# A change to a kernel

A Trainium2 kernel in Tile. Each change is traced through the code before it is run; then its result is given, and at the end why.

## The inputs

From the reference program:

~~~python
D_MODEL = 1024
BATCH = 1
SEQ = 512
DEPTH = 2
GRID_W = 64
CTX_LEN = 256
N_MIXERS = 2
N_ATTN_LAYERS = (DEPTH + N_MIXERS - 1) // N_MIXERS
N_RET_LAYERS = DEPTH // N_MIXERS
HEAD_DIM = 64
N_HEADS = D_MODEL // HEAD_DIM
N_KV_HEADS = N_HEADS // 4
GQA_GROUP = N_HEADS // N_KV_HEADS
WINDOW = 128
ATTN_BLOCK = 128
ATTN_PROJ = (N_HEADS + 2 * N_KV_HEADS) * HEAD_DIM
RET_HEADS = D_MODEL // 256
RET_QK_DIM = D_MODEL // RET_HEADS
RET_V_DIM = 2 * D_MODEL // RET_HEADS
RET_VWIDTH = 2 * D_MODEL
RET_CHUNK = 128
RET_PROJ = 2 * D_MODEL + 2 * RET_VWIDTH
D_FF = -(-8 * D_MODEL // (3 * 256)) * 256
ROPE_BASE = 10000.0
EPS = 1e-6
NEG_INF = -1e30
kernel_name = 'hybrid_swa_sink_retention_dit'
_drawn_inputs = setup_inputs
def setup_inputs(seed: int = 0) -> dict:
    key = jax.random.key(seed)
    ks = jax.random.split(key, 19)
    f32 = jnp.float32
    def nrm(k, shape, scale):
        return jax.random.normal(k, shape, f32) * scale
    gamma = 1.0 - 2.0 ** (-5.0 - np.arange(RET_HEADS))
    decay_init = jnp.asarray(np.log(gamma / (1.0 - gamma)), dtype=f32)
    return {
        'x': nrm(ks[0], (BATCH, SEQ, D_MODEL), 1.0),
        'c': nrm(ks[1], (BATCH, D_MODEL), 1.0),
        'ctx': nrm(ks[2], (BATCH, CTX_LEN, D_MODEL), 1.0),
        'c_ctx': nrm(ks[3], (D_MODEL,), 1.0),
        'ada_w': nrm(ks[4], (DEPTH, D_MODEL, 6 * D_MODEL), 0.5 * D_MODEL ** -0.5),
        'ada_b': nrm(ks[5], (DEPTH, 6 * D_MODEL), 0.02),
        'norm1_g': 1.0 + nrm(ks[6], (DEPTH, D_MODEL), 0.02),
        'norm2_g': 1.0 + nrm(ks[7], (DEPTH, D_MODEL), 0.02),
        'ffn_w_in': nrm(ks[8], (DEPTH, D_MODEL, 2 * D_FF), D_MODEL ** -0.5),
        'ffn_w_out': nrm(ks[9], (DEPTH, D_FF, D_MODEL), D_FF ** -0.5),
        'attn_w_qkv': nrm(ks[10], (N_ATTN_LAYERS, D_MODEL, ATTN_PROJ), D_MODEL ** -0.5),
        'attn_q_norm': 1.0 + nrm(ks[11], (N_ATTN_LAYERS, HEAD_DIM), 0.02),
        'attn_k_norm': 1.0 + nrm(ks[12], (N_ATTN_LAYERS, HEAD_DIM), 0.02),
        'attn_sink': nrm(ks[13], (N_ATTN_LAYERS, N_HEADS), 0.5),
        'attn_w_o': nrm(ks[14], (N_ATTN_LAYERS, N_HEADS * HEAD_DIM, D_MODEL), (N_HEADS * HEAD_DIM) ** -0.5),
        'ret_w_qkvg': nrm(ks[15], (N_RET_LAYERS, D_MODEL, RET_PROJ), D_MODEL ** -0.5),
        'ret_decay_logit': decay_init[None, None, :] + nrm(ks[16], (N_RET_LAYERS, 2, RET_HEADS), 0.01),
        'ret_gn_g': 1.0 + nrm(ks[17], (N_RET_LAYERS, RET_VWIDTH), 0.02),
        'ret_w_o': nrm(ks[18], (N_RET_LAYERS, RET_VWIDTH, D_MODEL), RET_VWIDTH ** -0.5),
    }
def setup_inputs(seed=0):
    import zlib
    import numpy as np
    out = dict(_drawn_inputs(seed))
    spreads = {}
    factors = {'norm1_g': 7.681,
     'norm2_g': 6.412,
     'attn_q_norm': 8.0,
     'attn_k_norm': 8.0,
     'attn_sink': 8.0,
     'ret_gn_g': 8.0}
    for name, (base, spread) in spreads.items():
        noise = np.random.default_rng([zlib.crc32(name.encode()), seed]).standard_normal(out[name].shape)
        drawn = base * np.exp(spread * noise) if base else spread * noise
        out[name] = jnp.asarray(drawn.astype(out[name].dtype))
    for name, factor in factors.items():
        out[name] = (out[name] * factor).astype(out[name].dtype)
    return out
~~~

## The kernel

This version passes the check below. Parts that the changes do not touch are left out, as marked.

~~~python
import math
from contextlib import ExitStack
import concourse.bass as bass
import concourse.tile as tile
from concourse import mybir
from concourse._compat import with_exitstack
F32 = mybir.dt.float32
F32R = mybir.dt.float32r
BF16 = mybir.dt.bfloat16
AF = mybir.ActivationFunctionType
ALU = mybir.AluOpType
P = 128
D = 1024
KT = D // P
SX = 512
SC = 256
# ... lines 17 to 27 left out
HALVES = (slice(0, 256), slice(256, 512))
C_ADAB = 0
# ... lines 30 to 42 left out
def dit_kernel(ctx, tc, xT, cT, crow, small, consts, masks, tabs0, tabs1, jtab, adaQ, adaN, adaT, wst, out):
    nc = tc.nc
    mult, add, sub = ALU.mult, ALU.add, ALU.subtract
    PSUM = bass.MemoryType.PSUM
    NTOK = (SX, SC)
    grid = ctx.enter_context(tc.tile_pool(name="grid", bufs=1, side="right"))
    nc.vector.memset(grid.tile([P, 56], F32, name="off_grid"), 0.0)
    cp = ctx.enter_context(tc.tile_pool(name="cp", bufs=1, reuse_waits="tile"))
    rp = ctx.enter_context(tc.tile_pool(name="rp", bufs=1, reuse_waits="tile"))
    psJ = ctx.enter_context(tc.tile_pool(name="psJ", bufs=1, reuse_waits="tile", space=PSUM))
    def T(pool, cols, tag, bufs, dt=F32):
        return pool.tile([P, cols], dt, tag=tag, bufs=bufs, name=tag)
    def pj(n=512):
        return T(psJ, 512, "pj", 2)[:, :n]
# ... lines 57 to 63 left out
    mods = {(l, s): cp.tile([P, 6, 8], F32, name=f"mod{l}{s}") for l in range(2) for s in range(2)}
# ... lines 65 to 75 left out
    def after(ins, others):
        for o in others:
            tc.add_manual_dep(ins.ins, o.ins.name, order, reason="table set turn")
    def ln_exp_turn():
        pre = nc.scalar.preload_act_table_set("natural_log_exp_and_others")
        after(pre, turn["silu"])
        turn.update(pre=pre, lnexp=[], silu=[])
    def lnexp(*args, **kw):
        ins = nc.scalar.activation(*args, **kw)
        after(ins, [turn["pre"]])
        turn["lnexp"].append(ins)
        return ins
    def silu(out_, in_):
        ins = nc.scalar.activation(out_, in_, AF.Silu)
        after(ins, turn["silu"][:1] or turn["lnexp"])
        turn["silu"].append(ins)
    def fold_gain(l, s, which, d0=0, d1=8):
        g0 = (2 * l + which) * 8
        nc.vector.scalar_tensor_tensor(acol[l, s, which][:, d0:d1], mods[l, s][:, 3 * which + 1, d0:d1], 1.0,
                                       gm2[:, g0 + d0:g0 + d1], add, mult)
    wpos, wsel, ring = [0], [0], []
    def w_raw(pool=None, bufs=2):
        raw = T(pool or rp, 1024, "wraw", bufs)
        nc.sync.dma_start(raw, wst[wpos[0]])
# ... lines 100 to 102 left out
        bufs = own
# ... lines 104 to 109 left out
    def next_w(pool, own=2, raw=None, behind=(), late=()):
        raw = raw or w_raw()
        w = w_parts(pool, own)
        after(split(raw, *w, behind), late)
# ... lines 114 to 129 left out
    def split(t, hi, lo, behind=()):
        after(nc.scalar.copy(hi, t), behind)
        return nc.vector.tensor_tensor(lo, t, hi, op=sub)
    def load_stream(s, engines=(nc.sync, nc.sync)):
# ... lines 134 to 142 left out
        else:
            for k in range(0, KT, 2):
                t = T(rp, 512, "res", 12)
                nc.sync.dma_start(t.rearrange("p (a n) -> p a n", a=2), cT[:, k:k + 2, :])
                res += [t[:, 0:SC], t[:, SC:2 * SC]]
# ... lines 148 to 150 left out
    def t_hn(n):
        return T(rp, 512, "hn", 2)[:, :n]
    def t_y(s):
        return T(rp, NTOK[s], f"y{s}", 1)
    def neg_half_rstd(y, z, tot, count, behind=()):
        after(lnexp(y, tot, AF.Ln, scale=1.0 / count, bias=eps), behind)
        lnexp(y, y, AF.Exp, scale=-0.5)
        ins = nc.scalar.activation(z, y, AF.Square, scale=0.5 / math.sqrt(count))
# ... lines 159 to 162 left out
    def add_square(s, k, t, c=slice(None), eng=nc.vector, tmp=t_sq, fresh=True):
# ... lines 164 to 167 left out
        sq = tmp(NTOK[s])[:, c]
# ... lines 169 to 171 left out
    def rms(s, c=slice(None), bank=pj, behind=()):
# ... lines 173 to 175 left out
        after(nc.tensor.matmul(tot, ones, y, start=True, stop=True), behind)
# ... lines 177 to 182 left out
    def h_tiles(s):
        hi = t_h(s)
        if s == 0:
            return hi, t_h(s)
        return hi[:, 0:SC], hi[:, SC:2 * SC]
    def modulate(l, s, which, k, res, h, c=slice(None), t=None, behind=()):
        y = ssq[s][:, c]
        if t is None:
            t = t_hn(y.shape[1])
        after(nc.vector.scalar_tensor_tensor(t, res[k][:, c], acol[l, s, which][:, k:k + 1], y, mult, mult), behind)
        hi, lo = h[0][:, c], h[1][:, c]
        b = mods[l, s][:, 3 * which, k:k + 1]
        nc.scalar.activation(hi, t, AF.Identity, bias=b)
        return nc.vector.scalar_tensor_tensor(lo, t, b, hi, add, sub)
# ... lines 197 to 202 left out
    def gated_add(s, l, part, d, o, res):
        return nc.vector.scalar_tensor_tensor(res[d], o, mods[l, s][:, part, d:d + 1], res[d], mult, add)
# ... lines 205 to 210 left out
    def ada_tile(l, part, d, streams, cr, behind, room):
# ... lines 212 to 214 left out
        for s in streams:
            junk = T(rp, 1024, "y0", 1, BF16) if l else T(room, 1024, "junk", 1, BF16)
            res.append(nc.vector.tensor_tensor_reduce(junk, w, cr[:, s * 1024:(s + 1) * 1024], 1.0,
                                                      sm_t[:, C_ADAB + l * 48 + j:C_ADAB + l * 48 + j + 1], mult, add,
                                                      mods[l, s][:, part, d:d + 1]))
            after(res[-1], behind)
# ... lines 221 to 235 left out
    after(nc.scalar.preload_act_table_set("silu_and_others"), turn["lnexp"])
    def unit_load(u):
        w = []
        for kk in range(4):
            w.append(T(st_p, 1024, "adan", 8))
            nc.sync.dma_start(w[kk], adaN[u, kk])
        return [t[:, a * 512:(a + 1) * 512] for t in w for a in range(2)]
    def ada_unit(u, w, bank=pT, ccol=ccol):
# ... lines 244 to 251 left out
        def finish():
# ... lines 253 to 255 left out
            for s in range(2):
                nc.vector.tensor_tensor(mods[0, s][:, part, d0:d0 + 4], tv[:, s, :],
# ... lines 258 to 265 left out
    def ada_quarter(q, w, fill):
# ... lines 267 to 281 left out
        bias = sm_t[:, C_ADAB:C_ADAB + 16].rearrange("p (f d) -> p f d", f=2)[:, :, 2 * q:2 * q + 2]
        def columns(s):
            col = mods[0, s][:, 0:2, 2 * q:2 * q + 2]
            nc.vector.tensor_tensor(col, tv[:, s, 0], bias, op=add)
# ... lines 286 to 297 left out
    def load_w(pool, tag, bufs):
        raw.append(T(pool, 1024, tag, bufs))
        nc.sync.dma_start(raw[-1], wst[wpos[0]])
# ... lines 301 to 304 left out
    def split_low():
        i = lows.pop(0)
        nc.vector.tensor_tensor(wkv[i][1], raw[i], wkv[i][0], op=sub)
    lows = [0, 1, 2, 3]
# ... lines 309 to 320 left out
    mtmp = [t_hn(min(4, NM - i) * P) for i in range(0, NM, 4)]
# ... lines 322 to 328 left out
    kvx = [pj(), pj()]
# ... lines 330 to 333 left out
    def squares0(s):
        for k in range(KT):
            add_square(s, k, res0[s][k], tmp=(lambda n: T(st_p, 512, "hs", 3)[:, :n], lambda n: T(st_p, SC, "sc", 2)[:, :n])[s])
# ... lines 337 to 341 left out
    def hidden0(s, *ks, between=()):
        y, ts = ssq[s], []
        for k in ks:
# ... lines 345 to 351 left out
            nc.scalar.activation(h[s][k][0], ts[-1], AF.Identity, bias=mods[0, s][:, 0, k:k + 1])
        for b in between:
            b()
        for k, t in zip(ks, ts):
            nc.vector.scalar_tensor_tensor(h[s][k][1], t, mods[0, s][:, 0, k:k + 1], h[s][k][0], add, sub)
    def keys(s, q):
        for j in range(2):
            o = kvx[j] if s == 0 else kvc[:, j * SC:(j + 1) * SC]
# ... lines 360 to 365 left out
    def values(s, q, tiles=None):
        first = None
        for t in tiles or ((0, 1, 2, 3), (4, 5))[s]:
            tok = slice((t - 4 * s) * P, (t - 4 * s) * P + P)
            o = kvv[t // 2][:, t % 2 * 256:t % 2 * 256 + 256]
            for k in (2 * q, 2 * q + 1):
                cs = slice((k % 4) * 256, (k % 4) * 256 + 256)
                (whi, wlo), (hi, lo) = wkv[2 + q // 2], h[s][k]
                for i, (a, b) in enumerate(((hi, whi), (hi, wlo), (lo, whi))):
# ... lines 375 to 378 left out
    with tc.manual_schedule(engines={mybir.EngineType.PE, mybir.EngineType.DVE, mybir.EngineType.Activation}):
        for n in (SX, SX, SX, SX, 256):
# ... lines 381 to 384 left out
        busy(SX)
# ... lines 386 to 431 left out
    kx, kc = {}, {}
# ... lines 433 to 435 left out
    for a, b, o in zip(kn, ksq, (kvx[0], kvc, kvx[1])):
        nc.scalar.activation(b, o, AF.Square)
        nc.scalar.activation(a, o, AF.Identity, scale=qk_gain[:, 1:2])
# ... lines 439 to 450 left out
    def key_parts(e, src, tag="k", bufs=8):
# ... lines 452 to 456 left out
        nc.vector.tensor_tensor(k1[64:128, :], src, hi_same, op=sub)
        nc.vector.tensor_tensor(k2[0:64, :], src, hi_same, op=sub)
        return k1, k2
    q, stats = {}, {}
    def make_q(j, raw=None):
# ... lines 462 to 464 left out
        else:
            rows = [[T(ap, 656, "pr", PRB, F32R)[:, :512] for _ in range(2)] for _ in range(2)]
            for i, (hi, lo) in enumerate(rows):
                split(raw[:, i * 512:(i + 1) * 512], hi, lo)
# ... lines 469 to 471 left out
        def part(s, k0, k1):
            if k0 == 0:
                o[s] = pj(NTOK[s])
            for k in range(k0, k1):
                mm3(o[s], parts_of(k), h[s][k], k == 0, k == KT - 1)
        def shape(s):
            n = NTOK[s]
            sq, qn = t_sq(n), t_hn(n)
            nc.scalar.activation(qn, o[s], AF.Identity, scale=qk_gain[:, 0:1])
# ... lines 481 to 491 left out
            else:
                qa, qb = qa[:, 0:SC], qa[:, SC:2 * SC]
            nc.scalar.copy(qa[0:64, :], qn[0:64, :])
            nc.scalar.copy(qb[64:128, :], qn[64:128, :])
            nc.vector.tensor_tensor(qa[64:128, :], qn[0:64, :], qa[0:64, :], op=sub)
            nc.vector.tensor_tensor(qb[0:64, :], qn[64:128, :], qb[64:128, :], op=sub)
            q[2 * j, s] = qa
            q[2 * j + 1, s] = qb
        def norms():
            tot = pj(12)
# ... lines 502 to 509 left out
            for e in range(2):
                hd = 2 * j + e
                nc.vector.tensor_scalar(ue[:, e], ue[:, e], nsink[:, hd:hd + 1], -4.0 / HD, op0=mult, op1=mult)
                stats[hd] = qs
# ... lines 514 to 524 left out
    with tc.manual_schedule(engines={mybir.EngineType.PE}):
        after(values(0, 2), [last_key])
# ... lines 527 to 535 left out
        for e in range(2):
            k1, k2 = key_parts(e, kn[1], "kc", 4)
            kc[e], kc[2 + e] = ((k1[:, c], k2[:, c]) for c in HALVES)
# ... lines 539 to 544 left out
    vt = []
    for t in range(6):
        v = T(akv, 256, "v", 6)
        nc.scalar.copy(v, kvv[t // 2][:, t % 2 * 256:t % 2 * 256 + 256])
        vt.append(v)
# ... lines 550 to 555 left out
    class Block:
# ... lines 557 to 562 left out
        def score(self, i):
            g, s, b, n = self.g, self.s, self.b, len(self.keys) * P
            hd, nl = 4 * g + i, len(self.lk) * P
# ... lines 566 to 568 left out
            qt = q[hd, s][:, b * P:(b + 1) * P]
            pt = T(ap, 656, "pr", PRB)[:, :n + 1]
            top = stats[hd][:, 1, c + hd % 2:c + hd % 2 + 1]
            nc.gpsimd.tensor_copy(pt[:, n:n + 1], top)
            lo, x0 = st[:, i % 2:i % 2 + 1], self.lk[0] * P if nl else 0
            if nl == 384:
                runs = [(nl, SC, 5 * P, [(0, SC, kc)]), (0, nl, 2 * P, [(0, nl, kx)])]
            elif nl == 0:
                runs = [(0, SC, 5 * P, [(0, SC, kc)])]
            elif b == 0:
                runs = [(0, n, 3 * P, [(0, nl, kx), (nl, SC, kc)])]
            else:
                runs = [(0, n, 0, [(0, SC, kc), (SC, nl, kx)])]
            for c0, w, m0, parts in runs:
                bank = pS()[:, :w]
                for p0, pw, kk in parts:
                    for r in range(2):
                        keys = kk[g][r] if kk is kc else kk[g][r][:, x0:x0 + pw]
                        nc.tensor.matmul(bank[:, p0:p0 + pw], qt, keys, start=r == 0, stop=r == 1)
                nc.vector.tensor_tensor_reduce(pt[:, c0:c0 + w], bank, mask[:, m0:m0 + w], 1.0, top, add, ALU.min, lo)
                top = lo
# ... lines 590 to 592 left out
            y = stats[hd][:, 0, c:c + 2]
            nc.vector.scalar_tensor_tensor(st[:, 2:4], st[:, 0:2], -1.0, y, mult, mult)
            for e in range(2):
                pt = self.pr[i - 1 + e]
                lnexp(pt, pt, AF.Exp, scale=y[:, e:e + 1], bias=st[:, 2 + e:3 + e], accum_out=st[:, 4 + e:5 + e])
# ... lines 598 to 614 left out
        def output(self):
            g, s, b = self.g, self.s, self.b
            O = pO()[:, :256]
            for ki, (t, tt) in enumerate(zip(self.keys, self.tt)):
                vg = vt[t][:, g * HD:(g + 1) * HD]
# ... lines 620 to 624 left out
            if g == NKV - 1:
# ... lines 626 to 628 left out
                for e in range(2):
                    hi, lo = o_t[s][2 * g + e]
                    cs = slice(b * P, b * P + P)
                    split(O[:, e * P:e * P + P], hi[:, cs], lo[:, cs])
# ... lines 633 to 645 left out
    def splits_o(g, s, bp):
        def head(e):
            def go(behind):
# ... lines 649 to 651 left out
                hi, lo = o_t[s][2 * g + e]
                cs = slice(bp * 256, bp * 256 + 256)
                split(src, hi[:, cs], lo[:, cs], behind)
# ... lines 655 to 667 left out
    after(nc.scalar.activation(t1, dec, AF.Abs), [turn["pre"]])
    lnexp(t1, t1, AF.Exp, scale=-1.0)
# ... lines 670 to 687 left out
    def context_out(d, w):
        o = pj(SC)
# ... lines 690 to 699 left out
    for g in range(NKV):
        final = g == NKV - 1
        for i, (s, b) in enumerate((latent + context, latent + context, mixed, late)[g]):
# ... lines 703 to 706 left out
            if (g, i) >= SPLIT_AT:
                first = len(parts_o) == 18
                for _ in range(PARTS_AT[g, i]):
                    parts_o.pop(0)([copy])
# ... lines 711 to 722 left out
    WIDE = SX + SC
    THIRDS = (slice(0, 384), slice(384, WIDE))
# ... lines 725 to 729 left out
    for d4 in range(0, KT, 4):
# ... lines 731 to 734 left out
        for d in range(d4, d4 + 4):
            o = pj(SX)
# ... lines 737 to 739 left out
            if (0, d) in WO_ADA:
                last_ada = ada_tile(0, *ada_wo.pop(0), (0, 1), cr, [ins], wo_p)
        for d in range(d4, d4 + 4) if d4 else ():
            ins = context_out(d, w[d - d4])
            if d == 4:
                after(last_ada[1], [ins])
# ... lines 746 to 749 left out
    def product(o, a, b, c0, first):
        for k in range(4):
            ws = slice(c0 + k * P, c0 + (k + 1) * P)
            (whi, wlo), (xhi, xlo) = (t[:, ws] for t in b), a(k)
            for i, (p, r) in enumerate(((whi, xhi), (wlo, xhi), (whi, xlo))):
                nc.tensor.matmul(o, p, r, start=first and k + i == 0, stop=k == 3 and i == 2,
                                 skip_group_check=not first)
    def quarter_sums(g, u, behind=()):
        l_, r_ = slice(0, 512), slice(512, 1024)
        after(nc.vector.tensor_tensor(g[:, l_], u[:, l_], g[:, l_], op=sub), behind)
        nc.vector.tensor_tensor(u[:, l_], u[:, r_], u[:, l_], op=sub)
        nc.vector.tensor_tensor(u[:, r_], u[:, r_], g[:, l_], op=sub)
        nc.vector.tensor_tensor(g[:, r_], g[:, r_], u[:, r_], op=sub)
    for s in range(2):
        fold_gain(0, s, 1)
    F = ExitStack()
    psF = F.enter_context(tc.tile_pool(name="psF", bufs=1, reuse_waits="tile", space=PSUM))
    Q = ExitStack()
    hq = Q.enter_context(tc.tile_pool(name="hq", bufs=1, reuse_waits="tile", side="right"))
    fp = F.enter_context(tc.tile_pool(name="fp", bufs=1, reuse_waits="tile"))
    quarter = lambda: T(hq, 768, "aq", 20, F32R)
    parts = lambda t: (t[:, 0:384], t[:, 384:768])
    bank = lambda n: T(psF, 512, n, 2)[:, 0:384]
    fp32 = [T(ep, 2 * WIDE, "act", 5) for _ in range(4)]
    tm = [fp32[k % 4][:, k // 4 * WIDE:(k // 4 + 1) * WIDE] for k in range(KT)]
    A = {(k, 0): parts(T(ep, 768, "aq", 8, F32R)) for k in range(KT)}
    A.update({(k, 1): parts(quarter()) for k in range(KT)})
    def latent_shape():
        h1 = THIRDS[0]
        for k in range(KT):
            t, b, (hi, lo) = tm[k], mods[0, 0][:, 3, k:k + 1], A[k, 0]
            nc.vector.scalar_tensor_tensor(t[:, 0:SX], xr[k], acol[0, 0, 1][:, k:k + 1], ssq[0], mult, mult)
            ins = nc.scalar.activation(hi, t[:, h1], AF.Identity, bias=b)
            end = nc.vector.scalar_tensor_tensor(lo, t[:, h1], b, hi, add, sub)
        return ins, end
    context_shifts = []
# ... lines 786 to 792 stand in the diff
                ins = nc.scalar.activation(t, t, AF.Identity, bias=mods[0, s][:, 3, k:k + 1])
                if s:
                    context_shifts.append(ins)
                else:
                    after(ins, [last_shape])
            split(tm[k][:, THIRDS[1]], *A[k, 1])
    park = T(fp, 2048, "crow", 1)
    def token_sums():
# ... lines 801 to 806 stand in the diff
            nc.vector.tensor_tensor(park[:, k * 384:(k + 1) * 384], t2[:, h1], t1[:, h1], op=sub)
            for n, t in ((1, t2[:, h2]), (3, t1[:, h2]), (2, t1[:, h1])):
                S[n, k] = parts(quarter())
                split(t, *S[n, k])
    def last_sum():
        for k in range(4):
            S[4, k] = parts(quarter())
            split(park[:, k * 384:(k + 1) * 384], *S[4, k])
    S = {}
    operand = {"11": lambda k: A[k, 0], "12": lambda k: A[k + 4, 0], "22": lambda k: A[k + 4, 1],
               **{n: (lambda k, n=n: S[n, k]) for n in (1, 2, 3, 4)}}
    def new_act():
        return T(ep, 2 * WIDE, "act", 5, F32R)
    def finish_half(a, i, t, up):
        nc.vector.tensor_tensor(t, t, up, op=mult)
        c = THIRDS[i]
        return split(t, a[:, c], a[:, c.start + WIDE:c.stop + WIDE])
    def project_half(w, i, tag):
        o = bank(tag)
        project(w, [A[k, i] for k in range(KT)], o)
        return o
    def gate_half(w, i):
        t = t_hn(384)
        silu(t, project_half(w, i, "X"))
        return t
    def plain(w, ts=()):
        a = new_act()
        ts = [*ts, *(gate_half(w[0], i) for i in range(len(ts), 2))]
        for i in range(2):
            finish_half(a, i, ts[i], project_half(w[1], i, "Y"))
        return a
    def first_two(w, w1):
        a, ts = new_act(), []
        for i in range(2):
            X, Y = bank("X"), bank("Y")
# ... lines 842 to 845 left out
            if i == 0:
                for shift in context_shifts:
                    after(shift, turn["silu"][-1:])
# ... lines 849 to 853 left out
    def ada_next(behind):
        if ada_q:
            ada_tile(*ada_q.pop(0), cr, [behind], fp)
    def seven():
        g, u = raw_turn(), raw_turn()
        l_, r_ = slice(0, 512), slice(512, 1024)
        b11 = w_parts(fp, 1)
        split(g, *b11)
        t1 = T(fp, 512, "bhi", 1, F32R), T(fp, 512, "blo", 1, F32R)
        nc.vector.tensor_tensor(g[:, l_], u[:, l_], g[:, l_], op=sub)
        split(g[:, l_], *t1)
        nc.vector.tensor_tensor(g[:, l_], u[:, r_], g[:, l_], op=sub)
        nc.vector.tensor_tensor(g[:, r_], g[:, r_], g[:, l_], op=sub)
        b24 = w_parts(fp, 1)
        half = split(g, *b24)
        nc.vector.tensor_tensor(u[:, l_], u[:, r_], u[:, l_], op=sub)
        b3 = w_parts(fp, 1)
        split(u, *b3)
        if cr:
            ada_next(half)
        X, Y, Z = bank("X"), bank("Y"), bank("Z")
        c11, c12, c22, c21 = t_hn(384), t_hn(384), t_sq(384), t_sq(384)
# ... lines 876 to 894 left out
    streams = ((0, xr, slice(0, SX)), (1, cres, slice(SX, WIDE)))
    ctx_sum = []
    def square_and_stats(s, d, t):
# ... lines 898 to 900 left out
        if d == 1:
            ln_exp_turn()
            rms(0)
            ctx_sum.append(pj(SC))
        for k in ((d - 2,) if 1 < d < KT - 1 else range(KT - 3, KT) if d == KT - 1 else ()):
            sq = t_sq(SC)
            nc.scalar.activation(sq, cres[k], AF.Square)
            nc.tensor.matmul(ctx_sum[0], ones, sq, start=k == 0, stop=k == KT - 1, skip_group_check=True)
    def spare_w(late=()):
        raw, w = w_raw(), (T(fp, 1024, "wraw", 1, F32R), T(fp, 1024, "adaw", 1, F32R))
        after(split(raw, *w), late)
        return w
    def output(acts, final):
# ... lines 914 to 916 left out
        def one(s, res, c, d):
            while len(w) * nd <= d:
                w.append(spare_w() if final and len(w) == 2 else next_w(fp, 1, raw_turn()))
            wd = w[d // nd]
            o = bank("X" if final else "Z")[:, 0:SC] if s else pj()
            for k in range(gsz):
                c0 = k * nd * P + (d % nd) * P
                mm3(o, (wd[0][:, c0:c0 + P], wd[1][:, c0:c0 + P]),
                    (acts[k][:, c], acts[k][:, c.start + WIDE:c.stop + WIDE]), k == 0, k == gsz - 1)
# ... lines 926 to 938 left out
    def unit(u):
# ... lines 940 to 945 left out
        return ada_unit(u, w, pj, columns)
# ... lines 947 to 959 left out
    for gsz in FFN_GROUPS:
        acts = []
        for i in range(gsz):
            if f < PLAIN:
                acts.append(first[f])
                if f == 1:
                    ends.pop(0)()
            else:
# ... lines 968 to 971 left out
                if f == PLAIN:
                    ends.pop(0)()
# ... lines 974 to 976 left out
                    ada_next(end)
            if i == 0 and prev is not None:
                output(prev, False)
            f += 1
        prev = acts
    assert not ada_q
    Q.close()
    H = ExitStack()
    hpool[0] = H.enter_context(tc.tile_pool(name="hR", bufs=1, reuse_waits="tile", side="right"))
    wsel[0] = 0
    output(prev, True)
    F.close()
    E.close()
    for l, s, w in ((1, 0, 0), (1, 1, 0), (1, 0, 1)):
        fold_gain(l, s, w)
    R = ExitStack()
    hS = H.enter_context(tc.tile_pool(name="hS", bufs=1, reuse_waits="tile", side="right"))
    psR = R.enter_context(tc.tile_pool(name="psR", bufs=1, reuse_waits="tile", space=PSUM))
    qw = R.enter_context(tc.tile_pool(name="qw", bufs=1, reuse_waits="tile"))
    qa = R.enter_context(tc.tile_pool(name="qa", bufs=1, reuse_waits="tile"))
    qp = R.enter_context(tc.tile_pool(name="qp", bufs=1, reuse_waits="tile"))
    W4 = lambda n: T(psR, 512, n, 2)
    hpool[1] = qp
    h_sum = [(T(hS, 512, "sA", 16, F32R), T(hS, 512, "sA", 16, F32R)) for _ in range(KT)]
    h_first = [T(hpool[0], 512, "aq", 12, F32R) for _ in range(4)]
    h_rest = [(T(hpool[0], 512, "aq", 12, F32R), T(hpool[0], 512, "aq", 12, F32R)) for _ in range(4)]
    chunk_base = wpos[0]
    def chunk(i, own=False):
        raw = T(qw, 1024, "wx", 4) if own else T(rp, 1024, "wraw", 2)
        nc.sync.dma_start(raw, wst[i])
        return raw
    def split_chunk(raw, behind=()):
# ... lines 1009 to 1015 stand in the diff
        def of(n):
            if isinstance(n, int):
                return lambda k: [a[:, HALVES[n % 2 if n < 3 else n == 3]] for a in sums[2 * k + (n in (2, 3))]]
            return lambda k: first(4 * (n[1] == "2") + k, int(n[0]) - 1)
        return of
    def token_sums(hm, part, sh2, sums, behind=()):
        q1, q2 = HALVES
        shift = mods[1, 0][:, part]
        nc.vector.tensor_tensor(sh2[:, 0:4], shift[:, 0:4], shift[:, 4:8], op=add)
        for k in range(4):
            t1, t2 = hm[k], hm[k + 4]
            after(nc.vector.scalar_tensor_tensor(t2[:, q2], t1[:, q2], sh2[:, k:k + 1], t2[:, q2], add, add), behind)
            nc.vector.tensor_tensor(t1[:, q2], t1[:, q1], t1[:, q2], op=sub)
            nc.vector.scalar_tensor_tensor(t1[:, q1], t2[:, q2], shift[:, k:k + 1], t1[:, q1], sub, sub)
            mid = split(t1, *sums[2 * k + 1])
            nc.vector.scalar_tensor_tensor(t2[:, q1], t2[:, q1], shift[:, k + 4:k + 5], t1[:, q1], add, sub)
            other_sums.append((t2, *sums[2 * k]))
        return mid
    def other_parts():
        while other_sums:
            split(*other_sums.pop(0))
    def first_quarters(k, half):
        if k < 4:
            return h_first[k][:, 0:SC], h_first[k][:, SC:2 * SC]
        return [a[:, HALVES[half]] for a in h_rest[k - 4]]
    quarter_of = operands(first_quarters, h_sum)
    def latent_norm(ks, behind=()):
        b, y = mods[1, 0], ssq[0]
        for k in ks:
            hm.append(t_qk(F32))
            t = hm[k]
            after(nc.vector.scalar_tensor_tensor(t, xr[k], acol[1, 0, 0][:, k:k + 1], y, mult, mult), behind)
            c = HALVES[0] if k < 4 else slice(0, SX)
            hi, lo = first_quarters(k, 0) if k < 4 else h_rest[k - 4]
            nc.scalar.activation(hi, t[:, c], AF.Identity, bias=b[:, 0, k:k + 1])
            nc.vector.scalar_tensor_tensor(lo, t[:, c], b[:, 0, k:k + 1], hi, add, sub)
    h_ctx = []
    def context_norm(behind):
        ssq[1] = t_y(1)
        neg_half_rstd(ssq[1], t_sq(SC), ctx_sum[0], D, behind)
        h, last = norm_mod(1, 1, 0, cres)
        h_ctx.extend(h)
        return last
    def context_half(i):
        return lambda k: h_ctx[4 * i + k]
    def product_q(o, a, w, first):
        for k in range(4):
            xhi, xlo = a(k)
            for e in range(2):
                ws = slice(k * 256 + e * P, k * 256 + e * P + P)
                for i, (p, r) in enumerate(((w[0], xhi), (w[1], xhi), (w[0], xlo))):
                    ins = nc.tensor.matmul(o[:, e * SC:(e + 1) * SC], p[:, ws], r, start=first and k + e + i == 0,
                                           stop=k == 3 and i == 2, skip_group_check=True)
        return ins
    def product_v(os, a, w, first, tiles=(0, 1), by_k=False):
        for t, k in ((t, k) for k in range(4) for t in tiles) if by_k else ((t, k) for t in tiles for k in range(4)):
            tok = slice(t * P, t * P + P)
            whi, wlo = (p[:, k % 2 * 512:k % 2 * 512 + 512] for p in w[k // 2])
            xhi, xlo = (x[:, tok] for x in a(k))
            for i, (p, r) in enumerate(((xhi, whi), (xhi, wlo), (xlo, whi))):
# ... lines 1076 to 1090 stand in the diff
        jt = T(qp, 1152, "rj", 1)
        nc.sync.dma_start(jt, jtab)
        lf, lb = lg[:, hd:hd + 1], lg[:, 4 + hd:5 + hd]
        nlb = dcol[:, 3, hd:hd + 1]
        dx, dcx, dt_ = T(qa, 896, "dx", 1), T(qa, 640, "dcx", 1), t_hn(256)
        after(lnexp(dx[:, 512:896], jt[:, 128:512], AF.Exp, scale=lf), behind)
        lnexp(dx[:, 0:384], jt[:, 0:384], AF.Exp, scale=nlb, bias=dcol[:, 2, hd:hd + 1])
        lnexp(dt_[:, 0:128], jt[:, 640:768], AF.Exp, scale=lf)
        lnexp(dt_[:, 128:256], jt[:, 768:896], AF.Exp, scale=lb)
        nc.vector.tensor_tensor(dt_, dt_, jt[:, 896:1152], op=mult)
        nc.vector.tensor_tensor(dx[:, 384:512], dt_[:, 0:128], dt_[:, 128:256], op=add)
        lnexp(dcx, jt[:, 0:640], AF.Exp, scale=lf, bias=dcol[:, 0, hd:hd + 1])
        sums = []
        for c in (slice(0, 320), slice(320, 640)):
            e = t_hn(320)
            lnexp(e, jt[:, c], AF.Exp, scale=nlb, bias=dcol[:, 1, hd:hd + 1])
            sums.append(nc.vector.tensor_tensor(dcx[:, c], dcx[:, c], e, op=add))
        if hd == 0:
            strip_sums.extend(sums)
        return dx, dcx
    strip_sums = []
    def rope_tables():
        t = T(qp, 1152, "rj", 1)[:, 0:1024]
        nc.sync.dma_start(t.rearrange("p (a n) -> p a n", a=2), tabs1)
        return t[:, 0:512], t[:, 512:1024]
    def first_weights_v(hd):
        return [split_chunk(chunk(chunk_base + 16 * hd + 4 + i)) for i in range(2)]
    def values_first(w, by_k=False):
        Y = [W4("Z"), W4("Z")]
        ins = product_v(Y, quarter_of("11"), w, True, by_k=by_k)
        vt = [T(rp, 512, "res", 12) for _ in range(4)]
        for t in range(2):
            nc.scalar.copy(vt[t], Y[t])
        return w, Y, vt, ins
    def context_values(w):
        c = [pj(), pj()]
        product_v(c, context_half(0), w, True)
        return c
    latent_norm(range(2))
    wsel[0] = 2
    b11 = first_weights_v(0)
    latent_norm(range(2, KT), [last_split[0]])
    b11, Yv, vt, ins = values_first(b11, True)
    normed = context_norm([ins])
    for hd in range(RH):
        bq = chunk_base + 16 * hd
        bv, bg = bq + 4, bq + 8
        def other_values():
            b21 = [split_chunk(chunk(bv + i)) for i in (2, 3)]
            Xv = [W4("X"), W4("X")]
            product_v(Xv, quarter_of("12"), b21, True)
            for t in range(2):
                nc.vector.tensor_tensor(vt[t], vt[t], Xv[t], op=add)
            c = cv if hd else context_values(b11)
            product_v(c, context_half(1), b21, False)
            vt.extend((T(rp, 512, "y0", 1), T(qp, 512, "vc", 1)))
            for t in range(2):
                nc.scalar.copy(vt[4 + t], c[t])
        if hd == 0:
            other_values()
        r11, r21 = chunk(bq), chunk(bq + 1)
        k11, k21 = split_chunk(r11), split_chunk(r21)
        if hd == 0:
            sums = token_sums(hm, 0, T(qp, 64, "sh2", 1), h_sum, [normed])
            dx, dcx = strips(0, [sums])
        cos1, sin1 = rope_tables()
        Y, X, kc = W4("Y"), W4("X"), W4("X")
        kt, qt = [[T(qa, 512, "gate", 4) for _ in range(2)] for _ in range(2)]
        halves = lambda o: enumerate((o[:, 0:SC], o[:, SC:2 * SC]))
        product_q(Y, quarter_of("11"), k11, True)
        for e, o in halves(Y):
            nc.scalar.copy(kt[e][:, HALVES[0]], o)
        product_q(X, quarter_of("12"), k21, True)
        later = [nc.vector.tensor_tensor(kt[e][:, HALVES[0]], kt[e][:, HALVES[0]], o, op=add)
                 for e, o in halves(X)]
# ... lines 1166 to 1175 stand in the diff
        w2 = split_chunk(r11, () if hd else [sums])
        other_parts()
        nc.vector.tensor_tensor(r21, r21, r11, op=sub)
        nc.vector.tensor_tensor(r11, q22, r11, op=sub)
        w1 = split_chunk(r11)
        first = [] if hd else [last_split[0]]
# ... lines 1182 to 1189 stand in the diff
            nc.scalar.copy(qt[e][:, HALVES[0]], o)
        product_q(Y2, quarter_of(1), w1, True)
        for e, o in halves(Y2):
            nc.scalar.copy(qt[e][:, HALVES[1]], o)
        product_q(Y, quarter_of(3), w3, False)
        for e, o in halves(Y):
            nc.vector.tensor_tensor(qt[e][:, HALVES[1]], qt[e][:, HALVES[1]], o, op=add)
        product_q(Y2, quarter_of(4), w22, False)
        for e, o in halves(Y2):
            nc.vector.tensor_tensor(qt[e][:, HALVES[0]], qt[e][:, HALVES[0]], o, op=add)
# ... lines 1200 to 1207 stand in the diff
        for i in range(2):
            g12.append(chunk(bg + i, True))
            g22 = chunk(bg + 2 + i, True)
            v11.append(chunk(bv + i))
# ... lines 1212 to 1223 stand in the diff
            nc.scalar.copy(gate[t], Yv[t])
# ... lines 1225 to 1241 stand in the diff
                khi, klo = kk[i]
                qhi, qlo = qh[i]
                nc.tensor.matmul(so, khi[:, tok], qhi, start=i == 0, stop=False)
                nc.tensor.matmul(so, khi[:, tok], qlo, start=False, stop=False)
                nc.tensor.matmul(so, klo[:, tok], qhi, start=False, stop=i == 1)
            sd = t_hn(SX)
            dec_ap = dx[:, 384 - 128 * mm:896 - 128 * mm] if s == 0 else dcx[:, 128 - 128 * mm:640 - 128 * mm]
            nc.vector.scalar_tensor_tensor(sd, so, 1.0 / 16.0, dec_ap, mult, mult)
            ss = T(qw, 1024, "wx", 4, F32R)
            split(sd, ss[:, 0:512], ss[:, 512:])
            return (v[:, 0:512], v[:, 512:]), (ss[:, 0:512], ss[:, 512:])
        def accumulate(m, v, sc):
            for n in range(4):
                ns = slice(n * P, n * P + P)
                nc.tensor.matmul(ov[n], sc[0][:, ns], v[0], start=m == 0, stop=False)
# ... lines 1257 to 1262 stand in the diff
            accumulate(m - 1, *pend)
            pend = cur
        accumulate(5, *pend)
# ... lines 1266 to 1272 stand in the diff
        last = hd == RH - 1
        product_v(Zg, quarter_of(1), w1, True)
        for t in range(2):
            nc.vector.tensor_tensor(gate[2 + t], gate[2 + t], Zg[t], op=add)
        product_v(Zg, quarter_of(4), w22, False, (0,))
        if hd:
            ln_exp_turn()
        small_t = T(rp, 256, "y1", 1)
        mv = small_t[:, 0:64]
        mean, var = mv[:, 0:8:2], mv[:, 1:8:2]
        r, z = mv[:, 8:12], mv[:, 12:16]
        for n in range(4):
            bst = small_t[:, 64 + 16 * n:70 + 16 * n]
            nc.vector.bn_stats(bst, ov[n])
            nc.vector.bn_aggr(mv[:, 2 * n:2 * n + 2], bst)
        lnexp(r, var, AF.Ln, bias=eps)
        lnexp(r, r, AF.Exp, scale=-0.5)
        nc.vector.tensor_tensor(z, r, r, op=mult)
        nc.vector.scalar_tensor_tensor(z, var, EPS, z, add, mult)
        nc.vector.tensor_scalar(z, z, -0.5, 1.5, op0=mult, op1=add)
        nc.vector.tensor_tensor(r, r, z, op=mult)
        for n in (2, 3, 0, 1):
            nc.vector.tensor_scalar(ov[n], ov[n], mv[:, 2 * n:2 * n + 1], r[:, n:n + 1], op0=sub, op1=mult)
        if not last:
            dx, dcx = strips(hd + 1)
        def gated(n):
            silu(gate[n], gate[n])
            nc.vector.tensor_tensor(gate[n], ov[n], gate[n], op=mult)
        tps, turns = [], []
        yt = [(t_qk(), t_qk()) for _ in range(4)]
        def transposes(i):
            if not tps:
# ... lines 1305 to 1308 left out
        def turned(c):
            for e, (hi, lo) in enumerate(yt):
                gn = sm_t[:, C_GN + hd * 4 + e:C_GN + hd * 4 + e + 1]
                turns.append(nc.scalar.activation(hi[:, c], tps[e][:, c], AF.Identity, scale=gn))
                nc.vector.scalar_tensor_tensor(lo[:, c], tps[e][:, c], gn, hi[:, c], mult, sub)
# ... lines 1314 to 1322 left out
        if not last:
            b11, Yv, vt, ins = values_first(first_weights_v(hd + 1))
            transposes(1)
            transposes(0)
            turned(slice(0, SX))
            cv = context_values(b11)
        wpos[0] = chunk_base + 16 * hd + 12
        w = []
        def out_tile(d, c, tags="XY"):
            while len(w) * 2 <= d:
                w.append(next_w(hpool[0]))
            oo = (W4(tags[d % 2]) if tags[d % 2] != "j" else pj())[:, c]
# ... lines 1335 to 1339 left out
            return nc.vector.scalar_tensor_tensor(xr[d][:, c], oo, mods[1, 0][:, 2, d:d + 1], xr[d][:, c], mult, add)
        if hd < RH - 1:
            for d in range(KT):
                out_tile(d, slice(0, SX))
            continue
        for i in range(4):
            if i < 2:
                raw = w_raw()
                w.append([[T(qp, 512, "hc", 8, F32R) for _ in range(2)] for _ in range(2)])
                for j in range(2):
                    split(raw[:, j * 512:(j + 1) * 512], w[i][0][j], w[i][1][j])
            else:
                w.append((T(rp, 1024, "whi", 2, F32R), T(rp, 1024, "wlo", 2, F32R)))
                split(w_raw(), *w[i], turns[3:4])
        H.close()
        hM, hW, hX = (ctx.enter_context(tc.tile_pool(name=n, bufs=1, reuse_waits="tile", side="right"))
                      for n in ("hM", "hW", "hX"))
        ahead = []
        def first_weights(room, behind=()):
            raw = w_raw()
            hi, lo = room()
            ahead.append((hi, lo))
            after(nc.scalar.copy(hi, raw), behind)
            nc.vector.tensor_tensor(lo, raw, hi, op=sub)
        wx_parts = lambda: (T(qw, 1024, "wx", 4, F32R), T(qw, 1024, "wx", 4, F32R))
        hW_parts = lambda: (T(hW, 1024, "whi", 2, F32R), T(hW, 1024, "wlo", 2, F32R))
        hm = [T(hM, 512, "hm", 8) for _ in range(KT)]
# ... lines 1367 to 1370 left out
        def second_norm(k, c, behind=()):
            return modulate(1, 0, 1, k, xr, hx[k], c, hm[k][:, c], behind)
        ln_exp_turn()
        for i, c in ((0, HALVES[1]), (1, HALVES[0])):
            for d in range(KT):
# ... lines 1376 to 1386 left out
                if i == 1 and d > 3:
                    after(ins, done[d - 4:d - 3])
# ... lines 1389 to 1392 left out
    def second_half(behind):
        norm_end.append(rms(0, HALVES[0], behind=behind))
# ... lines 1395 to 1411 left out
    def finish(go, uo):
        act, t = new_act(), t_hn(SX)
        silu(t, go)
        first_mult.append(nc.vector.tensor_tensor(t, t, uo, op=mult))
        first_end.append(split(t, *act))
# ... lines 1417 to 1430 left out
    def seven():
        g, u = w_raw(fp, 2), w_raw()
        b11 = w_parts(fp, 4)
        b22 = T(hM, 512, "hm", 8, F32R), T(hM, 512, "hm", 8, F32R)
        b14, b32 = w_parts(fp, 4), w_parts(fp, 4)
        split(g, *b11, norm_end)
        split(u[:, 512:1024], *b22, norm_end)
        quarter_sums(g, u, first_end[1:2])
        split(u, *b32, first_adds)
        split(g, *b14, first_adds)
        X, Y, Z = (T(psF, 512, n, 2)[:, 0:SC] for n in "XYZ")
        t, up = t_hn(SX), t_sq(SX)
# ... lines 1443 to 1462 left out
        split(t, *act)
        return act
    def output(acts, final):
# ... lines 1466 to 1468 left out
        for d in range(KT):
            while len(w) * nd <= d:
                w.append(next_w(fp, 4))
            wd = w[d // nd]
            o = pj()
# ... lines 1474 to 1477 left out
            if len(first_adds) < 2:
                first_adds.append(ins)
                after(first_mult[2], [ins])
# ... lines 1481 to 1484 left out
    for gsz in FFN_GROUPS:
        acts = []
        for i in range(gsz):
            if f < 2:
                acts.append(first[f])
            elif f == 2:
                w = [next_w(fp, behind=norm_end) for _ in range(2)]
                token_sums(hm, 3, sh2, sA)
# ... lines 1493 to 1504 left out
def _weight_stream(np, qkv, wo0, ffn_in, ffn_out, qkvg, wo1):
# ... lines 1506 to 1519 left out
    def ffn(w_in, w_out):
        def output(f0, gsz):
            nd = 1024 // (gsz * P)
            rows = w_out[f0 * P:(f0 + gsz) * P].reshape(gsz, P, D).transpose(1, 0, 2)
            for i in range(D // (nd * P)):
                ch.append(rows[:, :, i * nd * P:(i + 1) * nd * P].reshape(P, 1024))
        f0, prev = 0, None
        for gsz in FFN_GROUPS:
            for f in range(f0, f0 + gsz):
                ch.append(_cols(w_in, 128 * f, 128))
                ch.append(_cols(w_in, DFF + 128 * f, 128))
                if f == f0 and prev is not None:
                    output(*prev)
            prev = (f0, gsz)
            f0 += gsz
# ... lines 1535 to 1537 left out
    for hd in range(RH):
        k = qkvg[:, 1024 + 256 * hd:1280 + 256 * hd][:, perm].reshape(2, 4, P, 256).transpose(0, 2, 1, 3)
        q = qkvg[:, 256 * hd:256 * hd + 256][:, perm].reshape(2, 4, P, 256).transpose(0, 2, 1, 3)
        ch += [k[0].reshape(P, 1024), k[1].reshape(P, 1024), q[0].reshape(P, 1024), q[1].reshape(P, 1024)]
        for base in (2048, 4096):
            v = qkvg[:, base + 512 * hd:base + 512 * hd + 512].reshape(4, 2, P, 512).transpose(0, 2, 1, 3)
            ch += [v[i].reshape(P, 1024) for i in range(4)]
        rows = wo1[512 * hd:512 * hd + 512].reshape(4, P, D).transpose(1, 0, 2)
# ... lines 1546 to 1549 left out
def _angles(np, head_dim):
    ax = head_dim // 2
    inv = (np.float32(10000.0) ** (-np.arange(0, ax, 2, dtype=np.float32) / np.float32(ax))).astype(np.float32)
    pos = np.arange(SX)
# ... lines 1554 to 1582 left out
def _layout(np, x, c, ctx, c_ctx, ada_w, ada_b, norm1_g, norm2_g, ffn_w_in, ffn_w_out, attn_w_qkv,
            attn_q_norm, attn_k_norm, attn_sink, attn_w_o, ret_w_qkvg, ret_decay_logit, ret_gn_g, ret_w_o):
    f = np.float32
    xT = np.ascontiguousarray(x[0].T.reshape(KT, P, SX).transpose(1, 0, 2))
    cT = np.ascontiguousarray(ctx[0].T.reshape(KT, P, SC).transpose(1, 0, 2))
# ... lines 1588 to 1605 left out
    wst = _weight_stream(np, attn_w_qkv[0], attn_w_o[0], ffn_w_in, ffn_w_out, ret_w_qkvg[0], ret_w_o[0])
    return dict(xT=xT, cT=cT, crow=crow, small=small, consts=consts, masks=masks, tabs0=tabs0, tabs1=tabs1,
                jtab=jtab, adaQ=adaQ, adaN=adaN, adaT=adaT, wst=wst)
def kernel(**inputs):
# ... lines 1610 to 1619 left out
    args.append(nc.dram_tensor("out_0_dram", (P, KT, SX), F32, kind="ExternalOutput").ap())
# ... lines 1621 to 1624 left out
    return np.ascontiguousarray(y.transpose(1, 0, 2).reshape(D, SX).T)[None]
~~~

## The check

Each version is built for the chip and then run in the instruction-level simulator with its race detector on. The run must end, and the outputs must be finite and agree with the reference within bounds. A version can fail by a data race, a semaphore race, a deadlock, NaN or inf, wrong values, a read of memory that it has not written, or a refusal by the build. The simulator fills memory that was never written with NaN and refuses most reads of bytes that still belong to an earlier tile. Tile gives a tile its slot at its first write; tiles of one tag take their slots in the order in which the code first writes them, while other ready work may be reordered; a deadlock over slots is found when the kernel is built.

## Change 1, to the kernel above

~~~diff
--- before.py
+++ after.py
@@ -786,7 +786,7 @@
     def context_shape(behind):
         rms(1, behind=behind)
         for k in range(KT):
-            for s, c in ((0, slice(0, SX)), (1, slice(SX, WIDE))):
+            for s, c in ((0, slice(384, SX)), (1, slice(SX, WIDE))):
                 t = tm[k][:, c]
                 if s:
                     nc.vector.scalar_tensor_tensor(t, cres[k], acol[0, 1, 1][:, k:k + 1], ssq[1], mult, mult)
@@ -801,6 +801,8 @@
         h1, h2 = THIRDS
         for k in range(4):
             t1, t2 = tm[k], tm[k + 4]
+            for j in (k, k + 4):
+                nc.scalar.activation(tm[j][:, h1], tm[j][:, h1], AF.Identity, bias=mods[0, 0][:, 3, j:j + 1])
             nc.vector.tensor_tensor(t2[:, h2], t1[:, h2], t2[:, h2], op=add)
             nc.vector.tensor_tensor(t1[:, h2], t1[:, h1], t1[:, h2], op=sub)
             nc.vector.tensor_tensor(t1[:, h1], t2[:, h2], t1[:, h1], op=sub)
@@ -1009,7 +1011,7 @@
         w = w_parts(hpool[0])
         last_split[0] = split(raw, *w, behind)
         return w
-    last_split, hm, other_sums = [None], [], []
+    last_split, rope_end, rope_sum, hm, other_sums = [None], [None], [None], [], []
     def t_qk(dt=F32R):
         return T(hpool[0], 512, "qk", 8, dt)
     def operands(first, sums):
@@ -1076,15 +1078,15 @@
                 ins = nc.tensor.matmul(os[t], p, r, start=first and k + i == 0, stop=k == 3 and i == 2,
                                        skip_group_check=by_k or not first)
         return ins
-    def rope_pair(o, cos1, sin1):
+    def rope_pair(o, cos1, sin1, behind=()):
         res = []
         for op, f0, f1 in ((sub, cos1, sin1), (add, sin1, cos1)):
             a, b = t_hn(SX), t_sq(SX)
-            nc.vector.tensor_tensor(a, o[0], f0, op=mult)
-            nc.vector.tensor_tensor(b, o[1], f1, op=mult)
-            nc.vector.tensor_tensor(a, a, b, op=op)
+            after(nc.vector.tensor_tensor(a, o[0], f0, op=mult), behind)
+            after(nc.vector.tensor_tensor(b, o[1], f1, op=mult), behind)
+            rope_sum[0] = nc.vector.tensor_tensor(a, a, b, op=op)
             hi, lo = t_qk(), t_qk()
-            split(a, hi, lo)
+            rope_end[0] = split(a, hi, lo)
             res.append((hi, lo))
         return res
     def strips(hd, behind=()):
@@ -1166,10 +1168,13 @@
         product_q(kc, context_half(0), k11, True)
         product_q(kc, context_half(1), k21, False)
         kch = []
-        for e, o in halves(kc):
-            kk = T(qp, 512, "rkc", 2, F32R)
-            later.append(split(o, kk[:, 0:SC], kk[:, SC:]))
-            kch.append((kk[:, 0:SC], kk[:, SC:]))
+        def context_keys():
+            for e, o in halves(kc):
+                kk = T(qp, 512, "rkc", 2, F32R)
+                after(split(o, kk[:, 0:SC], kk[:, SC:]), [] if hd else rope_end)
+                kch.append((kk[:, 0:SC], kk[:, SC:]))
+        if hd:
+            context_keys()
         q12, q22 = chunk(bq + 2, True), chunk(bq + 3, True)
         nc.vector.tensor_tensor(q12, q22, q12, op=sub)
         nc.vector.tensor_tensor(r11, q12, r11, op=add)
@@ -1182,8 +1187,6 @@
         for ins in later:
             after(ins, first)
         w3, w22, w4 = (split_chunk(r, first) for r in (q12, q22, r21))
-        while strip_sums:
-            after(strip_sums.pop(), [last_split[0]])
         Y2 = W4("Y")
         product_q(Y, quarter_of(2), w2, False)
         for e, o in halves(Y):
@@ -1200,8 +1203,8 @@
         product_q(Y, quarter_of("22"), w4, False)
         for e, o in halves(Y):
             nc.scalar.copy(kt[e][:, HALVES[1]], o)
-        qh = rope_pair(qt, cos1, sin1)
         if hd:
+            qh = rope_pair(qt, cos1, sin1)
             other_values()
         g12, w2, w4 = [], [], []
         v11 = []
@@ -1212,12 +1215,28 @@
             nc.vector.tensor_tensor(g12[i], g22, g12[i], op=sub)
             nc.vector.tensor_tensor(v11[i], g12[i], v11[i], op=add)
             w2.append(split_chunk(v11[i]))
-        w3 = [split_chunk(g) for g in g12]
-        for i in range(2):
-            v21 = chunk(bv + 2 + i, True)
-            nc.vector.tensor_tensor(v21, v21, v11[i], op=sub)
-            w4.append(split_chunk(v21))
+        if hd:
+            w3 = [split_chunk(g) for g in g12]
+            for i in range(2):
+                v21 = chunk(bv + 2 + i, True)
+                nc.vector.tensor_tensor(v21, v21, v11[i], op=sub)
+                w4.append(split_chunk(v21))
+        else:
+            ready, w3, lows = last_split[:], [], []
+            for g in g12:
+                w3.append(split_chunk(g))
+                lows += last_split
+            for i in range(2):
+                nc.scalar.activation(v11[i], v11[i], AF.Identity, scale=-1.0)
+                nc.gpsimd.dma_start(v11[i], wst[bv + 2 + i], accum_op=add)
+            qh = rope_pair(qt, cos1, sin1, ready)
+            for low in lows:
+                after(low, rope_sum)
         kh = rope_pair(kt, cos1, sin1)
+        while strip_sums:
+            after(strip_sums.pop(), rope_end)
+        if hd == 0:
+            context_keys()
         gate = [T(qa, 512, "gate", 4) for _ in range(4)]
         product_v(Yv, quarter_of(2), w2, False)
         for t in range(2):
@@ -1225,17 +1244,20 @@
         product_v(Yv, quarter_of(3), w3, False)
         for t in range(2):
             nc.scalar.copy(gate[2 + t], Yv[t])
+        if hd == 0:
+            w4 = [split_chunk(v, rope_end) for v in v11]
         def last_values(t):
             product_v(Yv, quarter_of("22"), w4, False, (t,))
             nc.scalar.copy(vt[2 + t], Yv[t])
-        last_values(0)
+        if hd:
+            last_values(0)
         ov = [W4("X"), W4("X"), W4("Y"), W4("Y")]
         def scores(m):
             s = 0 if m < 4 else 1
             mm = m - 4 * s
             tok = slice(mm * P, mm * P + P)
             v = T(qw, 1024, "wx", 4, F32R)
-            split(vt[m], v[:, 0:512], v[:, 512:])
+            after(split(vt[m], v[:, 0:512], v[:, 512:]), [] if hd else rope_end)
             so = pj()
             kk = kh if s == 0 else kch
             for i in range(2):
@@ -1257,6 +1279,8 @@
                 nc.tensor.matmul(ov[n], sc[0][:, ns], v[1], start=False, stop=False)
                 nc.tensor.matmul(ov[n], sc[1][:, ns], v[0], start=False, stop=m == 5)
         pend = scores(0)
+        if hd == 0:
+            last_values(0)
         last_values(1)
         for m in range(1, 6):
             cur = scores(m)
@@ -1266,7 +1290,7 @@
         w1 = []
         for i in range(2):
             g, v = chunk(bg + i), chunk(bv + i)
-            nc.vector.tensor_tensor(g, g, v, op=sub)
+            after(nc.vector.tensor_tensor(g, g, v, op=sub), [] if hd else rope_end)
             w1.append(split_chunk(g))
         w22 = [split_chunk(chunk(bg + 2 + i)) for i in range(2)]
         Zg = [W4("Z"), W4("Z")]
~~~

### Trace

1. The hunks in order.
- H1 `context_shape`: the s=0 slice of `tm[k]` shrinks from 0:512 to 384:512.
- H2 first `token_sums`: new in-place ScalarE shift on `tm[j][:, 0:384]`, j = k, k+4.
- H3 new lists `rope_end`, `rope_sum`.
- H4 `rope_pair` takes `behind` and records its last sum and last low part.
- H5 context key splits (PSUM `kc`, tag "X"; tag "rkc") move into `context_keys()`, late for hd 0.
- H6 `strip_sums` edges removed here.
- H7 `qh` rope stays early only for hd > 0.
- H8 hd 0: `w3` splits, negation of `v11[i]`, accumulating GpSimd DMA into `v11[i]` (tag "wraw"), `qh`, manual edges, late `context_keys()`.
- H9 hd 0: `w4` split from `v11`; `last_values(0)` only for hd > 0; edge on the low part of `vt[m]`.
- H10 hd 0: `last_values(0)` after `scores(0)`.
- H11 edge from `g - v` to `rope_end`.

2. H1, H2: does every column get its shift once? `latent_shape` writes `t[:, 0:SX]` unshifted. `context_shape` now shifts 384:512 with `mods[0, 0]` and 512:768 with `mods[0, 1]`. `split(tm[k][:, THIRDS[1]], ...)` reads 384:768, all shifted. k = 0..3 gives j = 0,4; 1,5; 2,6; 3,7, so each `tm[j][:, h1]` is shifted once, before `t1[:, h1]` is read and before `park` reads `t2[:, h1]`. `A[k, 0]` is built from unshifted `t[:, h1]` with bias `b`; those reads precede the new write on the same tile. The call site of `token_sums()` is left out. The values match.

3. H8 arithmetic. Old: `w4 = v21 - v11`. New: `v11[i]` scaled by -1, then `wst[bv + 2 + i]` added, the same chunk the old `chunk(bv + 2 + i, True)` loaded. The Trainium skill, "DMA: Bandwidth & Descriptors", ties accumulation to GpSimd-issued DMAs, and this one is `nc.gpsimd.dma_start`, float32 to float32. It warns that nothing holds the bytes during an accumulate. The neighbours are the earlier reads in `split_chunk(v11[i])`, the negation, and the later split, all on the tile `v11[i]`, which Tile tracks. The result is V21 − v11, as before.

4. Tag "wraw", 2 slots, hd 0. `r11`, `r21` are released after the `w1` and `w4` splits. `v11[0]`, `v11[1]` take both slots and now live until `w4 = [split_chunk(v, rope_end) ...]`. Does another "wraw" tile come in between? `g12`, `g22` use `own=True` ("wx"). The next printed plain `chunk` is `g, v = chunk(bg + i), chunk(bv + i)`, after those splits. No overlap in printed lines.

5. Tag "wx", 4 slots. Order for hd 0: `q12`, `q22`, `g12[0]`, `g22`, `g12[1]`, `g22`, then `v`, `ss` of `scores(0)`; the two `v21` tiles drop out. `v` needs a `g22` or `g12` release; the low of `g12[0]` waits on `rope_sum` of `qh`, which needs no "wx" slot. Pressure falls.

6. Edges on `qh`. `ready = last_split[:]` copies the low part of `w2[1]`; `lows` collects the two `w3` lows. `after(low, rope_sum)` runs before `kh`, so it names the second sum of `qh`. Does that sum depend on anything behind the lows? It needs `qt`, the "rj" tables, "hn" and `t_sq` slots and `w2[1]`. `w2[1]` needs weight slots freed by the `product_q` matmuls, none of which read the new `w3` whose lows are in `lows`. The "qk" slots for `qh` come from `hm`, released in `token_sums` and at `other_parts()`. The chain has no loop.

7. H6/H8, strip sums and tag "hn", 2 slots. This is the new suspicion. `strips(0, [sums])` takes three "hn" tiles in code order: `dt_ = t_hn(256)`, then `e = t_hn(320)` for columns 0:320 (e0) and for 320:640 (e1).
- `dt_` takes slot A and is released after `dx[:, 384:512]` is written.
- e0 takes slot B, written by `lnexp(e, jt[:, c], ...)`. Its only reader is `tensor_tensor(dcx[:, c], dcx[:, c], e, op=add)`, sum 0.
- e1 takes slot A once `dt_` is released. Its only reader is sum 1.
- Both sums go to `strip_sums` under `if hd == 0`.

8. What do those sums wait for now? `after(strip_sums.pop(), rope_end)` stands after `kh = rope_pair(kt, cos1, sin1)`, so `rope_end[0]` is the low part of the second `kh` split: `tensor_tensor(lo, t, hi, op=sub)` with `t = a`. The removed block tied them to `last_split[0]`, the low part of the `r21` split, which reads a "wraw" tile and needs no "hn" slot. The new target reads an "hn" tile.

9. "hn" tiles between the strips and that target. In code order after e1: `a` of `qh` (sub), `a` of `qh` (add), `a` of `kh` (sub), `a` of `kh` (add), each `a = t_hn(SX)`, with `t_hn` printed as `T(rp, 512, "hn", 2)`. Tiles of one tag are first written in code order, so e0 and e1 get their slots before any `a`. The first `a` write, `tensor_tensor(a, o[0], f0, op=mult)`, needs slot A or B. Slot B frees after sum 0, slot A after sum 1. Both sums wait on `rope_end[0]`, which reads the fourth `a`, which cannot be written before the first. The cycle: first `a` → release of e0 or e1 → strip sum → `rope_end[0]` → fourth `a` → first `a`.

10. Can reordering break it? It needs the `a` tiles written before e0/e1, which the tag order forbids, or a third slot, and `bufs` is 2. One release would do, but `while strip_sums` empties the list, so both sums carry the edge. The definition of `order` is left out; any edge kind places the sums after that instruction on VectorE. Nothing printed opens the cycle.

11. H5, PSUM "X", 2 slots, hd 0. `X` and `kc` hold both banks; `kc` lives until `context_keys()` after `kh`. `other_values()` for hd 0 ran earlier, so the next "X" tiles are `ov[0]`, `ov[1]`, first written in `accumulate`, after `scores` has needed `kh`. `kch` is filled before `scores(4)` reads it. For hd > 0 the splits stay in place; only their `later` edge to `first` goes, and `first = []` there.

12. H9, H10. `vt[2]` is written in `last_values(0)`, after `scores(0)` (reads `vt[0]`) and before `scores(2)`. `Yv[0]` is read by `gate[2]` before the "22" product adds to it, in code order. `w4` is bound to the q-side value until reassigned to `[]`, then to the new splits before `last_values` runs. The slot counts in `w_parts` are partly left out. H11 points back to an instruction earlier in the code.

13. Weighing. The arithmetic of H1, H2 and H8 closes, and the slot orders of "wraw", "wx" and "X" close. One fault holds on every schedule: e0 and e1 occupy both "hn" slots while their readers wait on the last rope instruction, which needs those slots. A deadlock over slots is found at build, ahead of any run-time effect of the accumulating DMA. A refusal of that DMA remains a lesser possibility. The version is expected to fail by deadlock.

Verdict before the run: it deadlocks (chance of passing: 10 in 100).

### Result

The version deadlocked.

~~~text
DeadlockException: Deadlock detected!
Tile rj_10390 (needed by I-10391, InstDMACopy from kernel.py::1094) is waiting for a slot of tag 'rj' (without tag= or offset=, a tile's tag is its name) of pool 'qp' (bufs=1); all of that tag's slots are held by rj_9691.
Tile wraw_10301 (needed by I-10302, InstDMACopy from kernel.py::1008) is waiting for a slot of tag 'wraw' (without tag= or offset=, a tile's tag is its name) of pool 'rp' (bufs=2); all of that tag's slots are held by wraw_9971, wraw_9983.
Tile hn_10003 (needed by I-10005, InstTensorTensor from kernel.py::1085) is waiting for a slot of tag 'hn' (without tag= or offset=, a tile's tag is its name) of pool 'rp' (bufs=2); all of that tag's slots are held by hn_9685, hn_9688.
Tile sq_10022 (needed by I-10024, InstTensorTensor from kernel.py::1086) is waiting for a slot of tag 'sq' (without tag= or offset=, a tile's tag is its name) of pool 'rp' (bufs=2); all of that tag's slots are held by sq_10004, sq_10013.
Tile gate_10046 (needed by I-10074, InstTensorCopy from kernel.py::1243) is waiting for a slot of tag 'gate' (without tag= or offset=, a tile's tag is its name) of pool 'qa' (bufs=4); all of that tag's slots are held by gate_10045, gate_9696, gate_9697, gate_9698.
If the tiles on a line above must be live at the same time, raise bufs= for their tag or give some of them another tag.
  line 1645, in kernel: with tile.TileContext(nc) as tc:
~~~

## Trying a fix

Steps 7 to 9 found it: `hn_9685` and `hn_9688` are e0 and e1, and `hn_10003` is the first `a` of `qh`, at line 1085. The strip sums must run before the ropes. Hanging them on `ready`, the low part of `w2[1]`, still keeps them late.

~~~diff
--- before.py
+++ after.py
@@ -1235,5 +1235,5 @@
         kh = rope_pair(kt, cos1, sin1)
         while strip_sums:
-            after(strip_sums.pop(), rope_end)
+            after(strip_sums.pop(), ready)
         if hd == 0:
             context_keys()
~~~

`ready` needs no "hn" slot. The message shows it reachable: `sq_10004` and `sq_10013` were written by multiplies that also wait on it. After it both sums free e0 and e1, so the four `a` tiles can follow. The "rj", "wraw", "sq" and "gate" waits then likely clear. What remains is a loop that the first hid, among the other `rope_end` edges or left-out slot counts, or trouble with the accumulating DMA. Chance of passing: 82 in 100.

The patched version passed the check.

The run confirms that the edge to `rope_end` closed the loop and that `ready` opens it; the patched version was not run on a chip. The patch cures the fault but gives up part of the change: the strip sums are no longer made to wait for the ropes. "The strip sums must run before the ropes" is too strong: step 10 has "One release would do", and temporaries outside "hn" would not need even that.

## Why change 1 failed

The slot rule stated with the check decides the case: a tile needs a free slot at its first write, and tiles of one tag are first written in code order. Before the change the sums followed `last_split[0]`, a weight split ahead of the ropes that needs no "hn" slot, so both `e` tiles were free in time for the first `a`.

On a chip. The build stops while the instructions are being ordered, so no program exists and nothing reaches a chip.

The trace in hindsight. Steps 7, 8 and 9 decided it, and they hold. The patched version keeps the accumulating GpSimd DMA as it was and passes, so the refusal that step 13 left open is settled for build and simulator. Steps 2 and 12 rested on left-out lines and said so, and step 10 named the left-out definition of `order`; step 6 rested on the partly unprinted `w_parts` slot counts without saying so.

To carry over. When a manual ordering edge delays the last reader of a tile, list the tiles of the same tag that are written between that tile and the edge's target. If the delayed tiles fill `bufs` and the target depends on a later tile of that tag, the slots form a cycle.
